# A change to a kernel

A Trainium2 kernel in raw Bass. Each change is traced through the code before it is run; then its result is given, and at the end why.

## The inputs

From the reference program:

~~~python
D_MODEL = 1024
BATCH = 1
SEQ = 512
DEPTH = 2
GRID_W = 64
CTX_LEN = 256
N_BRANCH = 4
BRANCH_W = D_MODEL // 2
GDN_HEADS = 4
GDN_DK = BRANCH_W // GDN_HEADS
GDN_DV = BRANCH_W // GDN_HEADS
GDN_CONV = 4
GDN_CHUNK = 64
HY_W = BRANCH_W
HY_ORDER = 2
HY_CONV = 3
HY_EMB = 33
HY_BANDS = (HY_EMB - 1) // 2
HY_FH = 64
HY_DECAY_TARGET = 1e-2
HY_FAST_PCT = 0.3
HY_SLOW_PCT = 1.5
HY_MIN_DECAY = math.log(HY_DECAY_TARGET) / HY_SLOW_PCT
HY_MAX_DECAY = math.log(HY_DECAY_TARGET) / HY_FAST_PCT
GQA_HEADS = 4
GQA_KV = 2
GQA_HD = BRANCH_W // GQA_HEADS
DIFF_HEADS = 4
DIFF_HD = BRANCH_W // DIFF_HEADS
DIFF_QK = DIFF_HD // 2
Q_BLOCK = 128
ROPE_THETA = 10000.0
EPS = 1e-6
ALPHA = (2.0 * DEPTH) ** 0.25
BETA = (8.0 * DEPTH) ** -0.25
N_IN = (3 * GDN_HEADS * GDN_DK + 4 * GDN_HEADS + BRANCH_W + 4 * HY_W + 2 * GQA_HEADS * GQA_HD + 2 * GQA_KV * GQA_HD
        + 4 * DIFF_HEADS * DIFF_QK + DIFF_HEADS * DIFF_HD + BRANCH_W + N_BRANCH * D_MODEL)
F32 = jnp.float32
~~~

The reference program's inputs, by name, type and shape:

~~~text
x: float32 [1, 512, 1024]
c: float32 [1, 1024]
ctx: float32 [1, 256, 1024]
c_ctx: float32 [1024]
w_ada: float32 [2, 1024, 3072]
b_ada: float32 [2, 3072]
w_in: float32 [2, 1024, 11792]
gdn_conv: float32 [2, 4, 1536]
gdn_a_log: float32 [2, 2, 4]
gdn_dt_bias: float32 [2, 2, 4]
gdn_norm: float32 [2, 128]
hy_conv: float32 [2, 3, 1536]
hy_w1: float32 [2, 33, 64]
hy_b1: float32 [2, 64]
hy_w2: float32 [2, 64, 64]
hy_b2: float32 [2, 64]
hy_w3: float32 [2, 64, 64]
hy_b3: float32 [2, 64]
hy_w4: float32 [2, 64, 2048]
hy_freq: float32 [2, 64]
hy_bias: float32 [2, 2, 512]
gqa_qn: float32 [2, 128]
gqa_kn: float32 [2, 128]
diff_lam: float32 [2, 4, 64]
diff_norm: float32 [2, 128]
w_br: float32 [2, 4, 512, 1024]
w_out: float32 [2, 1024, 1024]
ln_g: float32 [2, 1024]
ln_b: float32 [2, 1024]
~~~

## The kernel

This version passes the check below. Parts that the changes do not touch are left out, as marked.

~~~python
import math
from contextlib import ExitStack
import numpy as np
import concourse.bass as bass
from concourse import mybir
D = 1024
LAT, CTX = 512, 256
TOK = LAT + CTX
DEPTH = 2
BW = D // 2
HEADS, HD = 4, 128
KV = 2
# ... lines 13 to 17 left out
P = 128
KT = D // P
LT, CT = LAT // P, CTX // P
NT = LT + CT
# ... lines 22 to 28 left out
PAR_GC, PAR_HC, PAR_QN, PAR_KN, PAR_GN, PAR_DN, PAR_AL, PAR_DT, PAR_LAM, PAR_B, PAR_FR, NPAR = (
    0, 48, 84, 85, 86, 87, 88, 96, 104, 360, 363, 364)
C_ID, C_LE, C_GT, C_GE, C_LT, C_ONE, C_SWAP, C_EPS = range(8)
# ... lines 32 to 34 left out
ALU, ACT, AX = mybir.AluOpType, mybir.ActivationFunctionType, mybir.AxisListType
# ... lines 36 to 70 left out
    def done(self, ins, name):
        ins.then_inc(self.sems[name], 1)
        self.made[name] = self.made.get(name, 0) + 1
    def own(self, name):
        self.eng.wait_ge(self.sems[name], self.made[name])
    def step(self, ins, name):
        self.done(ins, name)
        self.own(name)
    def take(self, name, n=1):
        self.due[name] = self.due.get(name, 0) + n
        self.eng.wait_ge(self.sems[name], self.due[name])
# ... lines 82 to 90 left out
def trunk(nc, A, out):
    es = ExitStack()
    with es:
        def sb(name, shape, dt=f32, stack=es):
            return stack.enter_context(nc.sbuf_tensor("t_" + name, shape, dt))
# ... lines 96 to 118 left out
        ps = es.enter_context(nc.psum_tensor("ps", [P, 8, 512], f32))
        def slot(i):
            return ps[:, 2 * i:2 * i + 2, :].rearrange("p a b -> p (a b)")
        u_hi = sb("u_hi", [P, KT, TOK], f32r)
        with ExitStack() as m:
            u_lo = sb("u_lo", [P, KT, TOK], f32r, m)
# ... lines 125 to 130 left out
        cst = sb("cst", [P, 8, P])
        masks = sb("masks", [P, 2, LEVELS, P], u8)
        par = sb("par", [P, NPAR])
# ... lines 134 to 142 left out
        eps = cst[:, C_EPS, 0:1]
        eps128 = cst[:, C_EPS, 1:2]
# ... lines 145 to 167 left out
        with ExitStack() as m:
            qT, kT = sb("g_qT", [P, HEADS, TOK], stack=m), sb("g_kT", [P, HEADS, TOK], stack=m)
            gtok = sb("gtok", [P, NT, BW], stack=m)
            state = sb("state", [P, 2, BW], stack=m)
            ab = sb("ab", [P, NT, 16], stack=m)
            gs = sb("gs", [P, 10, NT * 8], stack=m)
            ec = sb("ec", [P, 5, NT * 8], stack=m)
            gsc = sb("gsc", [P, 4, NT * 8], stack=m)
            ssq = sb("ssq", [P, 4, NT * HEADS], stack=m)
            with ExitStack() as m2:
# ... lines 178 to 181 left out
                wab_hi, wab_lo = sb("wab_hi", [P, KT * 16], f32r, m2), sb("wab_lo", [P, KT * 16], f32r, m2)
            with ExitStack() as m2:
                grp = sb("grp", [P, 2, 7, BW], stack=m2)
        ktok = acc[:, 0:NT * BW].rearrange("p (i w) -> p i w", i=NT)
# ... lines 186 to 254 left out
        def _(sp):
# ... lines 256 to 299 left out
            for l in range(DEPTH):
# ... lines 301 to 322 left out
                sp.wait_ge(sems["ln_t"], KT * (l + 1))
# ... lines 324 to 379 left out
        def _(pe):
            ln = Lane(pe, sems)
            at, nslot, freed, owner = [0], [0], {}, {}
            def claim(*banks):
                for b in banks:
                    if b in owner:
                        name, n = owner.pop(b)
                        pe.wait_ge(sems[name], n)
            def lend(name, *banks):
                freed[name] = freed.get(name, 0) + 1
                for b in banks:
                    owner[b] = (name, freed[name])
# ... lines 392 to 400 left out
            def mm3(o, lh, ll, rh, rl, first, last):
                pe.matmul(o, lh, rh, start=first, stop=False)
                pe.matmul(o, lh, rl, start=False, stop=False)
                return pe.matmul(o, ll, rh, start=False, stop=last)
# ... lines 405 to 413 left out
            def project(full, reader):
# ... lines 415 to 423 left out
                lend(reader, 2 * i, 2 * i + 1)
            def spread(src, n, i, name, reader):
                claim(2 * i, 2 * i + 1)
# ... lines 427 to 429 left out
                lend(reader, 2 * i, 2 * i + 1)
            def network(l, i):
# ... lines 432 to 437 left out
                claim(6, 7)
# ... lines 439 to 442 left out
            def ada(l):
# ... lines 444 to 446 left out
                for n in range(6):
                    claim(n % 4)
                    for q in range(4):
                        r, _ = piece()
                        for kk in range(2):
                            k = 2 * q + kk
                            last = pe.matmul(ps[0:2, n % 4, :], cs[:, k, :], r[:, kk * 512:(kk + 1) * 512],
                                             start=k == 0, stop=k == KT - 1)
                        ln.done(last, "stream_used")
                    lend("ada_row", n % 4)
# ... lines 457 to 461 left out
                claim(4)
                for j in range(16):
                    last = pe.transpose(ps[:, 4, 2 * j:2 * j + 2], mrow[0:2, j * P:(j + 1) * P], cst[0:2, C_ID, 0:2])
                ln.done(last, "ada_t")
                lend("ada_mod", 4)
                if l:
                    network(l, 2)
            def filters(l):
# ... lines 470 to 472 left out
                def taps(x, t):
# ... lines 474 to 476 left out
                    claim(2 * i, 2 * i + 1)
# ... lines 478 to 482 left out
                    lend("f_ps", 2 * i, 2 * i + 1)
                for t in range(g[0][2]):
                    taps(0, t)
                for x, (st, t0, nt, o) in enumerate(g):
# ... lines 487 to 494 left out
            def forward(st, nt, zh, zl, reader, between=None):
                for m in range(4 if st == 0 else 1):
                    hi, lo = piece()
                    for mm in range(1 if st == 0 else 2):
                        i = nslot[0] % 2
                        nslot[0] += 1
                        claim(2 * i, 2 * i + 1)
                        for e in range(2):
                            for t in range(nt):
                                c0 = ((mm * 2 + e) * nt + t) * P
                                last = mm3(slot(i)[:, e * BW:(e + 1) * BW], hi[:, c0:c0 + P], lo[:, c0:c0 + P],
                                           zh(e, t), zl(e, t), t == 0, t == nt - 1)
                        lend(reader, 2 * i, 2 * i + 1)
# ... lines 508 to 510 left out
            def build_u(l):
                ln.take("ln_x", NT)
                for k in range(KT):
                    spread(lambda t: acc_t[:, t, k * P:(k + 1) * P], NT, k % 2, "ln_t", "ln_u")
                ln.take("ln_split", KT)
            def gdn_project(l):
                full = l == 0
                def after(j):
                    if j < 4:
                        ln.take("q_sq")
                        claim(4 + 2 * (j % 2))
                        for t in range(tiles(full)):
                            last = pe.matmul(ps[:, 4 + 2 * (j % 2), t:t + 1], gsq[:, j % 2, t * P:(t + 1) * P],
                                             ones[:, 0:1], start=True, stop=True)
                        ln.done(last, "q_sum")
                        lend("q_sum_ok", 4 + 2 * (j % 2))
# ... lines 527 to 555 stand in the diff
                def decays(t):
                    for d in range(2):
                        ln.take("g_gm")
                        claim(4 * d)
                        ln.done(pe.matmul(ps[:, 4 * d, :], cst[:, C_GE if d else C_LE, :], m_buf[:, d, :],
                                          start=True, stop=True), "g_d")
                        lend("g_ed", 4 * d)
                def k_by_k(t):
                    for d in range(2):
                        tok = slice(chunk(t, d) * P, (chunk(t, d) + 1) * P)
                        claim(4 * d)
                        ln.done(heads(4 * d, lambda h, c: kT[:, h, tok], lambda h, c: kT[:, h, tok]), "g_kk")
                        lend("g_m", 4 * d)
                def turn_m():
                    for d in range(2):
                        ln.take("g_m")
                        claim(4 * d)
                        ln.done(turn(4 * d, m_buf[:, d, :]), "g_mt")
                        lend("g_mt_ok", 4 * d)
                decays(0)
                k_by_k(0)
                turn_m()
                for t in range(NT):
                    cc = [chunk(t, d) for d in range(2)]
                    outs = [l == 0 or c < LT for c in cc]
                    for lv in range(1, LEVELS):
                        for d in range(2):
                            B = 4 * d
                            if lv == 1:
                                ln.take("g_mt_ok")
                                ln.take("g_x0")
                            else:
                                ln.take("g_x")
                            claim(B + 1)
                            ln.done(heads(B + 1, lambda h, c: grp[:, d, 2, c], lambda h, c: grp[:, d, 3, c]), "g_q")
                            lend("g_q_ok", B + 1)
                        if lv == LEVELS - 1:
                            for d in range(2):
                                tok = slice(cc[d] * P, (cc[d] + 1) * P)
                                pe.wait_ge(sems["g_s"], 11 * l + 1 + (2 * (t - 1) + d + 1 if t else 0))
                                claim(4 * d + 2)
                                ln.done(heads(4 * d + 2, lambda h, c: kT[:, h, tok], lambda h, c: state[:, d, c]),
                                        "g_ks")
                                lend("g_r", 4 * d + 2)
                            if t + 1 < NT:
                                turn_m()
                        for d in range(2):
                            B = 4 * d
                            ln.take("g_q_ok")
                            if lv > 1:
                                ln.take("g_y")
                            if lv < LEVELS - 1:
                                claim(B + 2)
                                ln.done(heads(B + 2, lambda h, c: grp[:, d, 4, c], lambda h, c: grp[:, d, 5, c]),
                                        "g_p")
                                lend("g_x", B + 2)
                            if lv <= IN_DVE:
                                lend("g_y")
                                continue
                            claim(B + 3)
                            ln.done(heads(B + 3, lambda h, c: grp[:, d, 5, c], lambda h, c: grp[:, d, 4, c]), "g_pt")
                            lend("g_y", B + 3)
                        if lv == 1:
                            for d in range(2):
                                if outs[d]:
                                    B, tok = 4 * d, slice(cc[d] * P, (cc[d] + 1) * P)
                                    claim(B + 3)
                                    ln.done(heads(B + 3, lambda h, c: qT[:, h, tok], lambda h, c: kT[:, h, tok]),
                                            "g_qk")
                                    lend("g_a", B + 3)
                        if lv == 2:
                            for d in range(2):
                                if outs[d]:
                                    ln.take("g_a")
                                    claim(4 * d)
                                    ln.done(turn(4 * d, grp[:, d, 0, :]), "g_at")
                                    lend("g_at_ok", 4 * d)
                        if lv == 3 and t + 1 < NT:
                            decays(t + 1)
                        if lv == 4 and t + 1 < NT:
                            k_by_k(t + 1)
                    for d in range(2):
                        B = 4 * d
                        ln.take("g_y")
                        ln.take("g_r")
                        claim(B + 2)
                        ln.done(heads(B + 2, lambda h, c: grp[:, d, 4, c], lambda h, c: grp[:, d, 0, c]), "g_vn")
                        lend("g_vn_ok", B + 2)
                    for d in range(2):
                        B, tok = 4 * d, slice(cc[d] * P, (cc[d] + 1) * P)
                        if outs[d]:
                            claim(B)
                            ln.done(heads(B, lambda h, c: qT[:, h, tok], lambda h, c: state[:, d, c]), "g_oi")
                            lend("g_o1", B)
                            ln.take("g_at_ok")
                        ln.take("g_vn_ok")
                        if t < NT - 1:
                            ln.take("g_ktail")
                            claim(B + 1)
                            ln.done(heads(B + 1, lambda h, c: grp[:, d, 3, c], lambda h, c: grp[:, d, 5, c]), "g_su")
                            lend("g_s", B + 1)
                        if outs[d]:
                            claim(B + 3)
                            ln.done(heads(B + 3, lambda h, c: grp[:, d, 6, c], lambda h, c: grp[:, d, 5, c]), "g_oa")
                            lend("g_o2", B + 3)
            def out_norm(l, tok):
                ln.take("on_x", tiles(l == 0))
                for h in range(HEADS):
                    spread(lambda t: tok[:, t, h * P:(h + 1) * P], tiles(l == 0), 2 + h % 2, "on_t", "on_ok")
            def merge(l):
# ... lines 666 to 669 left out
                for p in range(4):
# ... lines 671 to 673 left out
                    for dd in range(2):
                        i = 2 + dd
                        claim(2 * i, 2 * i + 1)
                        for k in range(BT):
                            for a, b in segs(full):
                                c0 = (dd * BT + k) * P
                                last = mm3(slot(i)[:, a:b], hi[:, c0:c0 + P], lo[:, c0:c0 + P],
                                           b_hi[:, k, a:b], b_lo[:, k, a:b], k == 0, k == BT - 1)
                        ln.done(last, "stream_used" if dd else "mg_br")
                        lend("mg_acc", 2 * i, 2 * i + 1)
            def hyena(l):
# ... lines 685 to 691 left out
                for o in range(2):
# ... lines 693 to 698 left out
                    for st, t0, nt in streams(l):
# ... lines 700 to 702 left out
                        claim(4, 5, 6, 7)
                        for q in range(4 if st == 0 else 1):
                            hi, lo = piece()
                            for mm in range(1 if st == 0 else 2):
                                m = q if st == 0 else mm
                                ln.take("hy_y")
                                for j in range(4):
                                    for e in range(2):
                                        c0 = (mm * 2 + e) * w
                                        last = mm3(ps[:, 4 + j, 0:w], y_hi[:, m, e, j * P:(j + 1) * P],
# ... lines 713 to 715 left out
                        for j in range(4):
                            lend("hy_inv", 4 + j)
# ... lines 718 to 720 left out
            def attend(l, diff):
                full = l == 0
                nqk = 8 if diff else 6
                def after(j):
# ... lines 725 to 729 left out
                    claim(6)
                    ln.done(pe.matmul(ps[:, 6, :], swap, pT[:, j % 2, 0:LAT], start=True, stop=True), "at_sw")
                    if diff:
                        lend("at_qk", 6)
                        return
                    ln.take("at_sq")
                    if j < 4:
                        claim(7)
# ... lines 738 to 741 left out
                        lend("at_qk", 6, 7)
# ... lines 743 to 856 left out
        def _(act):
# ... lines 858 to 875 left out
            def run(o, i, f, **kw):
                return act.activation(o, i, f, **kw)
# ... lines 878 to 883 left out
            def deviation():
                ln.take("ln_var")
                ln.done(run(rstd[:, :], mv[:, :, 1], ACT.Sqrt, bias=eps), "ln_sd")
# ... lines 887 to 904 left out
            def filters(l):
                for st, t0, nt, o in groups(l):
                    for m in range(4 if st == 0 else 1):
                        pieces_used()
                        for mm in range(1 if st == 0 else 2):
# ... lines 910 to 913 left out
                            ln.step(run(hstage[:, n % 2, :], s, ACT.Copy, scale=1.0 / (nt * P)), "f_stage")
# ... lines 915 to 919 left out
            def build_u(l):
                for k in range(KT):
                    ln.take("ln_t")
                    ln.lag("ln_split", 2)
                    for r, (a, b) in enumerate(segs(True)):
                        last = run(uf[:, k % 2, a:b], slot(k % 2)[:, a:b], ACT.Identity,
                                   scale=mod[:, 8 + k, r:r + 1], bias=mod[:, k, r:r + 1])
                    ln.done(last, "ln_u")
            def gdn_project(l):
                def tok(j):
                    if j < 4:
                        return
                    h, dst = j % 4, ktok if j < 8 else vtok
                    ln.take("kv_t")
                    ln.done(run(dst[:, :, h * P:(h + 1) * P],
                                slot(2 + j % 2)[:, 0:TOK].rearrange("p (t c) -> p t c", t=NT), ACT.Copy), "kv_tok")
                for j in range(12):
                    w = width(l == 0 or j >= 4)
                    pieces_used()
                    s = next_slot()
                    ln.done(run(gcv[:, j % 2, 0:w], s[:, 0:w], ACT.Copy, scale=par[:, 4 * j + 1:4 * j + 2]), "cv_tap")
                    ln.take("cv_done")
                    if j < 4:
                        ln.step(run(qT[:, j, 0:w], gcv[:, j % 2, 0:w], ACT.Silu), "act_step")
                        ln.lag("q_sum", 2)
                        ln.done(run(gsq[:, j % 2, 0:w], qT[:, j, 0:w], ACT.Square), "q_sq")
# ... lines 946 to 964 stand in the diff
                        ln.take("g_d")
                        ln.done(run(grp[:, d, 1, :], ps[:, 4 * d, :], ACT.Exp), "g_ed")
                def turned_m():
                    for d in range(2):
                        ln.take("g_mt")
                        ln.done(run(grp[:, d, 2, :], ps[:, 4 * d, :], ACT.Copy), "g_mt_ok")
                decays()
                turned_m()
                for t in range(NT):
                    outs = [l == 0 or chunk(t, d) < LT for d in range(2)]
                    for lv in range(1, LEVELS):
                        for d in range(2):
                            ln.take("g_q")
                            ln.done(run(grp[:, d, 5, :], ps[:, 4 * d + 1, :], ACT.Copy), "g_q_ok")
                        if lv == 2:
                            for d in range(2):
                                if outs[d]:
                                    ln.take("g_at")
                                    ln.done(run(grp[:, d, 6, :], ps[:, 4 * d, :], ACT.Copy), "g_at_ok")
                        if lv == 3 and t + 1 < NT:
                            decays()
                        if lv == LEVELS - 1 and t + 1 < NT:
                            turned_m()
                    for d in range(2):
                        ln.take("g_vn")
                        ln.done(run(grp[:, d, 5, :], ps[:, 4 * d + 2, :], ACT.Copy), "g_vn_ok")
            def out_norm(l, ss, w):
                n = HEADS * tiles(l == 0)
                ln.take("on_ss")
                ln.done(run(ss[:, 1, 0:n], ss[:, 0, 0:n], ACT.Sqrt, scale=1.0 / HD, bias=eps), "on_sd")
                for h in range(HEADS):
                    ln.take("on_t")
                    ln.done(run(oT[:, h, 0:width(l == 0)], slot(2 + h % 2)[:, 0:width(l == 0)], ACT.Copy, scale=w),
                            "on_ok")
            def merge(l):
# ... lines 1000 to 1007 left out
                for p in range(4):
                    for dd in range(2):
# ... lines 1010 to 1012 left out
                        ln.done(run(sg[:, dd, 0:w], s[:, 0:w], ACT.Sigmoid), "mg_sg")
                    pieces_used(1)
            def conv_tap(l, ftile, j, last=False):
# ... lines 1016 to 1023 left out
                ln.done(run(hcv[:, j % 2, 0:w], s[:, 0:w], ACT.Copy, scale=par[:, c:c + 1]), "cv_tap")
# ... lines 1025 to 1045 left out
            def attend(l, diff):
                nqk, nv = (8, 4) if diff else (6, 2)
                def late(j):
# ... lines 1049 to 1054 left out
                    elif not diff and j >= 4:
                        ln.take("at_sum")
                        act.wait_ge(sems["at_qk"], qk0 + j)
                        ln.done(run(atok[:, 1:3, :].rearrange("p a b -> p (a b)")[:, 0:TOK], slot(2)[:, 0:TOK],
                                    ACT.Sqrt, scale=1.0 / HD, bias=eps), "at_rs")
# ... lines 1060 to 1092 left out
                def exps(n):
# ... lines 1094 to 1097 left out
                    for c in range(nh):
# ... lines 1099 to 1101 left out
                        ln.done(run(prob[:, i % (2 * nh), 0:nk], slot(i % 2)[:, 0:nk], ACT.Exp, scale=sc,
                                    bias=amx[:, 0, 4 + i % 4:5 + i % 4], accum_out=amx[:, 1, i % 4:i % 4 + 1]), "at_exp")
# ... lines 1104 to 1156 left out
        def _(dve):
# ... lines 1158 to 1164 left out
            def tt(o, a, b, op):
                return dve.tensor_tensor(o, a, b, op)
            def ts(o, a, s1, s2, op0, op1=None):
                if op1 is None:
                    return dve.tensor_scalar(o, a, s1, None, op0)
                return dve.tensor_scalar(o, a, s1, s2, op0, op1)
            def stt(o, a, s, b, op0, op1):
                return dve.scalar_tensor_tensor(out=o, in0=a, scalar=s, in1=b, op0=op0, op1=op1)
            def step(ins):
                ln.step(ins, "dve_step")
# ... lines 1175 to 1203 left out
            def rows_turned():
# ... lines 1205 to 1209 left out
                ln.done(ts(mod[:, 8:16, :], t[:, 8:16, :], 1.0, None, ALU.add), "ada_mod")
            def stats(i):
                layer_stats(acc_t[:, i, :], bst[:, i, :, :], mv[:, i, :], "ln_var" if i == NT - 1 else "dve_step")
            def normed():
                ln.take("ln_sd")
                step(dve.reciprocal(rstd[:, :], rstd[:, :]))
                for i in range(NT):
                    ln.done(ts(acc_t[:, i, :], acc_t[:, i, :], mv[:, i, 0:1], rstd[:, i:i + 1], ALU.subtract, ALU.mult),
# ... lines 1218 to 1261 left out
            def filters(l):
# ... lines 1263 to 1265 left out
                for x, (st, t0, nt, o) in enumerate(g):
# ... lines 1267 to 1269 left out
                    for t in range(nt):
# ... lines 1271 to 1277 left out
                        tt(sdf[:, 0, :], hfb[:, 0, :], hfb[:, 1, :], ALU.add)
                        step(tt(sdf[:, 1, :], hfb[:, 0, :], hfb[:, 1, :], ALU.subtract))
                        if t == 0:
                            step(tt(sdf[0:1, 0, :], sdf[0:1, 0, :], hyb[:, o * BW:(o + 1) * BW], ALU.add))
# ... lines 1282 to 1287 left out
            def build_u(l):
                for k in range(KT):
                    ln.take("ln_u")
                    split(uf[:, k % 2, :], u_hi[:, k, :], u_lo[:, k, :], "ln_split")
            def conv(s, cv, full, taps, c0, signal):
                ln.take("cv_tap")
                todo = [(a, b, x) for x in range(taps) if x != 1 for a, b in segs(full)]
                for n, (a, b, x) in enumerate(todo):
                    w = par[:, c0 + x:c0 + x + 1]
                    if x == 0:
                        ins = stt(cv[:, a + 1:b], s[:, a:b - 1], w, cv[:, a + 1:b], ALU.mult, ALU.add)
                    else:
                        ins = stt(cv[:, a:b - x + 1], s[:, a + x - 1:b], w, cv[:, a:b - x + 1], ALU.mult, ALU.add)
# ... lines 1301 to 1304 left out
            def gdn_project(l):
                full = l == 0
                dve.wait_ge(sems["ld_ab"], 16 * (l + 1))
                step(dve.memset(ssq[:, 0, :], 1.0))
                split(wab[:, :], wab_hi[:, :], wab_lo[:, :], "ab_w")
                def late(j):
                    if j < 4:
                        ln.take("q_sum")
# ... lines 1313 to 1354 stand in the diff
                ln.take("cum_exp")
                for d in range(2):
                    def dirs(x):
                        return x.rearrange("p (t d h) -> p t d h", t=NT, d=2)[:, :, d, :]
                    up = dirs(ec[:, 2 * d, :])
                    rq = ssq[:, 2, :].rearrange("p (t h) -> p t h", t=NT)
                    step(tt(dirs(gsc[:, 2, :]), up, rq, ALU.mult))
                    step(ts(dirs(gsc[:, 3, :]), up, -1.0, None, ALU.mult))
            def gdn_scan(l):
                g9 = gs[:, 9, :]
                def log_decays(t, d):
                    c = chunk(t, d)
                    m = cst[:, C_LT if d else C_GT, :]
                    for h in range(HEADS):
                        i = c * 8 + d * 4 + h
                        last = ts(m_buf[:, d, h * P:(h + 1) * P], m, g9[:, i:i + 1], None, ALU.mult)
                    ln.done(last, "g_gm")
                def each(f):
                    for h in range(HEADS):
                        last = f(h, slice(h * P, (h + 1) * P))
                    return last
                def m_of(t):
                    for d in range(2):
                        i0 = chunk(t, d) * 8 + d * 4
                        ln.take("g_ed")
                        ln.take("g_kk")
                        ln.step(each(lambda h, s: stt(m_buf[:, d, s], ps[:, 4 * d, s],
                                                      gsc[:, 1, i0 + h:i0 + h + 1], grp[:, d, 1, s],
                                                      ALU.mult, ALU.mult)), "g_m")
                def first_x(d):
                    x = by_head(grp[:, d, 3, :])
                    step(dve.tensor_copy(x, over_heads(ident)))
                    step(dve.copy_predicated(x, over_heads(masks[:, d, 0, :]), by_head(m_buf[:, d, :])))
                    ln.step(dve.transpose(grp[:, d, 4, :], grp[:, d, 3, :]), "g_x0")
                def results(t):
                    for d in range(2):
                        B, c = 4 * d, chunk(t, d)
                        i0 = c * 8 + d * 4
                        if l == 0 or c < LT:
                            ln.take("g_oi")
                            ln.step(each(lambda h, s: stt(gtok[:, c, s], ps[:, B, s], gsc[:, 2, i0 + h:i0 + h + 1],
                                                          gtok[:, c, s], ALU.mult, ALU.add)), "g_o1")
                            ln.take("g_oa")
                            ln.step(tt(gtok[:, c, :], ps[:, B + 3, :], gtok[:, c, :], ALU.add), "g_o2")
                for d in range(2):
                    log_decays(0, d)
                m_of(0)
                for d in range(2):
                    first_x(d)
                for t in range(NT):
                    cc = [chunk(t, d) for d in range(2)]
                    outs = [l == 0 or c < LT for c in cc]
                    if t:
                        results(t - 1)
                    for lv in range(1, LEVELS):
                        for d in range(2):
                            B = 4 * d
                            x, y = by_head(grp[:, d, 3, :]), by_head(grp[:, d, 4, :])
                            if lv < LEVELS - 1:
                                ln.take("g_p")
                                ln.step(dve.copy_predicated(x, over_heads(masks[:, d, lv, :]),
                                                            by_head(ps[:, B + 2, :])), "g_x")
                            if lv <= IN_DVE:
                                ln.step(dve.transpose(grp[:, d, 4, :], grp[:, d, 3, :]), "g_y")
                                continue
                            ln.take("g_pt")
                            ln.step(dve.copy_predicated(y, over_heads(masks[:, 1 - d, lv, :]),
                                                        by_head(ps[:, B + 3, :])), "g_y")
                        if lv == 1:
                            for d in range(2):
                                if outs[d]:
                                    B, c = 4 * d, cc[d]
                                    ln.take("g_qk")
                                    step(each(lambda h, s: stt(grp[:, d, 0, s], ps[:, B + 3, s],
                                                               ssq[:, 2, c * HEADS + h:c * HEADS + h + 1],
                                                               grp[:, d, 1, s], ALU.mult, ALU.mult)))
                                    a = by_head(grp[:, d, 0, :])
                                    ln.done(tt(a, a, over_heads(cst[:, C_LE if d else C_GE, :]), ALU.mult), "g_a")
                        if lv == 2 and t + 1 < NT:
                            for d in range(2):
                                log_decays(t + 1, d)
                        if lv == LEVELS - 2:
                            if t + 1 < NT:
                                m_of(t + 1)
                            for d in range(2):
                                c = cc[d]
                                i0 = c * 8 + d * 4
                                ln.take("g_ks")
                                step(each(lambda h, s: stt(grp[:, d, 0, s], ps[:, 4 * d + 2, s],
                                                           gsc[:, 3, i0 + h:i0 + h + 1], vtok[:, c, s],
                                                           ALU.mult, ALU.add)))
                                ln.done(each(lambda h, s: ts(grp[:, d, 0, s], grp[:, d, 0, s],
                                                             gsc[:, 0, i0 + h:i0 + h + 1], None, ALU.mult)), "g_r")
                                if t < NT - 1:
                                    ln.done(each(lambda h, s: ts(grp[:, d, 3, s], ktok[:, c, s],
                                                                 ec[:, 2 * d + 1, i0 + h:i0 + h + 1], None,
                                                                 ALU.mult)), "g_ktail")
                    if t < NT - 1:
                        for d in range(2):
                            i0 = cc[d] * 8 + d * 4
                            ln.take("g_su")
                            ln.step(each(lambda h, s: stt(state[:, d, s], state[:, d, s],
                                                          ec[:, 4, i0 + h:i0 + h + 1], ps[:, 4 * d + 1, s],
                                                          ALU.mult, ALU.add)), "g_s")
                            first_x(d)
                results(NT - 1)
            def out_norm(l, tok, ss, tmp):
                nt = tiles(l == 0)
                for i in range(nt):
                    step(tt(tmp, tok[:, i, :], tok[:, i, :], ALU.mult))
                    ins = dve.tensor_reduce(ss[:, 0, i * HEADS:(i + 1) * HEADS], by_head(tmp), AX.X, ALU.add)
# ... lines 1466 to 1470 left out
                step(dve.reciprocal(ss[:, 1, 0:nt * HEADS], ss[:, 1, 0:nt * HEADS]))
                for i in range(nt):
                    x = by_head(tok[:, i, :])
                    r = ss[:, 1, i * HEADS:(i + 1) * HEADS].unsqueeze(2).broadcast_to([P, HEADS, P])
                    ln.done(tt(x, x, r, ALU.mult), "on_x")
            def merge(l, first):
# ... lines 1477 to 1484 left out
                for p in range(4):
# ... lines 1486 to 1488 left out
                    for dd in range(2):
# ... lines 1490 to 1496 left out
                        else:
                            step(tt(yv[:, 0:w], s[:, 0:w], sg[:, dd, 0:w], ALU.mult))
                            ln.step(tt(acc_f[:, k, 0:w], acc_f[:, k, 0:w], yv[:, 0:w], ALU.add), "mg_acc")
            def hyena(l):
# ... lines 1501 to 1508 left out
                for o in range(2):
# ... lines 1510 to 1518 left out
                    for st, t0, n in streams(l):
                        nf = 4 if st == 0 else 2
                        for m in range(nf):
# ... lines 1522 to 1533 left out
                            step(tt(ht[:, 1, :], ht[:, 1, :], ht[:, 2, :], ALU.add))
# ... lines 1535 to 1544 left out
            def attend(l, diff):
# ... lines 1546 to 1551 left out
                if diff:
                    lp = par[:, PAR_LAM:PAR_LAM + 4 * DQK].rearrange("p (i c) -> p i c", i=4)
                    for i in range(2):
                        step(tt(lamt[:, :], lp[:, 2 * i, :], lp[:, 2 * i + 1, :], ALU.mult))
                        ln.step(dve.tensor_reduce(lam[:, i:i + 1], lamt[:, :], AX.X, ALU.add),
# ... lines 1557 to 1703 left out
def shape_tables():
# ... lines 1705 to 1708 left out
    cst = np.zeros((P, 8, P), f)
# ... lines 1710 to 1718 left out
    for lv in range(LEVELS):
# ... lines 1720 to 1761 left out
def lay_out(x):
    L = DEPTH
# ... lines 1764 to 1774 left out
    par = np.zeros((L, P, NPAR), np.float32)
# ... lines 1776 to 1806 left out
~~~

## The check

Each version is built for the chip and then run in the instruction-level simulator with its race detector on. The run must end, and the outputs must be finite and agree with the reference within bounds. A version can fail by a data race, a semaphore race, a deadlock, NaN or inf, wrong values, a read of memory that it has not written, or a refusal by the build. The simulator fills memory that was never written with NaN and refuses most reads of bytes that still belong to an earlier tile.

## Change 1, to the kernel above

~~~diff
--- before.py
+++ after.py
@@ -527,29 +527,30 @@
                     else:
                         ln.take("cv_silu")
                         spread(lambda t: gsl[:, j % 2, t * P:(t + 1) * P], NT, 2 + j % 2, "kv_t", "kv_tok")
+                ln.take("ab_w")
+                claim(7)
+                for t in range(NT):
+                    for k in range(KT):
+                        last = mm3(ps[:, 7, t * 16:(t + 1) * 16], u_hi[:, k, t * P:(t + 1) * P],
+                                   u_lo[:, k, t * P:(t + 1) * P], wab_hi[:, k * 16:(k + 1) * 16],
+                                   wab_lo[:, k * 16:(k + 1) * 16], k == 0, k == KT - 1)
+                ln.done(last, "ab_ps")
+                lend("ab_act", 7)
                 for j in range(12):
                     project(full or j >= 4, "cv_done")
                     if j:
                         after(j - 1)
+                    if j == 4:
+                        ln.take("ab_g")
+                        claim(5)
+                        for x, c in enumerate((C_LE, C_GT, C_GE, C_LT, C_ONE)):
+                            last = pe.matmul(ps[:, 5, 48 * x:48 * x + 48], cst[:, c, :], gs[:, 9, :], start=True, stop=True)
+                        ln.done(last, "cum_ps")
+                        lend("cum_exp", 5)
                 after(11)
-                ln.take("ab_w")
-                claim(0, 1)
-                for t in range(NT):
-                    for k in range(KT):
-                        last = mm3(ps[:, 0, t * 16:(t + 1) * 16], u_hi[:, k, t * P:(t + 1) * P],
-                                   u_lo[:, k, t * P:(t + 1) * P], wab_hi[:, k * 16:(k + 1) * 16],
-                                   wab_lo[:, k * 16:(k + 1) * 16], k == 0, k == KT - 1)
-                ln.done(last, "ab_ps")
-                lend("ab_act", 0, 1)
                 ln.take("k_norm")
                 for h in range(HEADS):
                     spread(lambda t: ktok[:, t, h * P:(h + 1) * P], NT, 1 + h % 3, "k_t", "k_t_ok")
-                ln.take("ab_g")
-                claim(0)
-                for x, c in enumerate((C_LE, C_GT, C_GE, C_LT, C_ONE)):
-                    last = pe.matmul(ps[:, 0, 48 * x:48 * x + 48], cst[:, c, :], gs[:, 9, :], start=True, stop=True)
-                ln.done(last, "cum_ps")
-                lend("cum_exp", 0)
                 ln.take("k_t_ok", HEADS)
             def gdn_scan(l):
                 freed["g_s"] = freed.get("g_s", 0) + 1
@@ -946,19 +947,24 @@
                     else:
                         ln.done(run(gsl[:, j % 2, :], gcv[:, j % 2, :], ACT.Silu), "cv_silu")
                     tok(j - 1)
+                    if j == 2:
+                        ln.take("ab_z")
+                        run(gs[:, 4, :], gs[:, 2, :], ACT.Exp, scale=-1.0)
+                        run(gs[:, 8, 0:8], par[:, PAR_AL:PAR_AL + 8], ACT.Exp)
+                        ln.done(run(gsc[:, 0, :].rearrange("p (t c) -> p t c", t=NT), ab[:, :, 8:16], ACT.Sigmoid),
+                                "ab_act")
+                    if j == 5:
+                        ln.take("cum_ps")
+                        ln.done(run(ec[:, :, :], ps[:, 5, 0:240].rearrange("p (x c) -> p x c", x=5), ACT.Exp),
+                                "cum_exp")
+                    if j == 10:
+                        ln.take("k_sum")
+                        run(ssq[:, 2, :], ssq[:, 0, :], ACT.Sqrt, scale=float(HD), bias=eps128)
+                        ln.done(run(ssq[:, 3, :], ssq[:, 1, :], ACT.Sqrt, bias=eps), "k_sd")
                 tok(11)
-                ln.take("k_sum")
-                run(ssq[:, 2, :], ssq[:, 0, :], ACT.Sqrt, scale=float(HD), bias=eps128)
-                ln.done(run(ssq[:, 3, :], ssq[:, 1, :], ACT.Sqrt, bias=eps), "k_sd")
-                ln.take("ab_z")
-                run(gs[:, 4, :], gs[:, 2, :], ACT.Exp, scale=-1.0)
-                run(gs[:, 8, 0:8], par[:, PAR_AL:PAR_AL + 8], ACT.Exp)
-                ln.done(run(gsc[:, 0, :].rearrange("p (t c) -> p t c", t=NT), ab[:, :, 8:16], ACT.Sigmoid), "ab_act")
                 for h in range(HEADS):
                     ln.take("k_t")
                     ln.done(run(kT[:, h, :], slot(1 + h % 3)[:, 0:TOK], ACT.Copy), "k_t_ok")
-                ln.take("cum_ps")
-                ln.done(run(ec[:, :, :], ps[:, 0, 0:240].rearrange("p (x c) -> p x c", x=5), ACT.Exp), "cum_exp")
             def gdn_scan(l):
                 def decays():
                     for d in range(2):
@@ -1313,42 +1319,53 @@
                         t = tiles(full)
                         dst = ssq[:, 0, :].rearrange("p (t h) -> p t h", h=HEADS)[:, 0:t, j]
                         ln.done(dve.tensor_copy(dst, ps[:, 4 + 2 * (j % 2), 0:t]), "q_sum_ok")
+                kh = ktok.rearrange("p i (h d) -> p (i h) d", h=HEADS)
+                g = [gs[:, i, :] for i in range(10)]
+                def log_decay_argument():
+                    ln.take("ab_ps")
+                    step(dve.tensor_copy(ab[:, :, :].rearrange("p t c -> p (t c)"), ps[:, 7, 0:NT * 16]))
+                    g0 = g[0].rearrange("p (t c) -> p t c", t=NT)
+                    step(tt(g0, ab[:, :, 0:8], par[:, PAR_DT:PAR_DT + 8].unsqueeze(1).broadcast_to([P, NT, 8]),
+                            ALU.add))
+                    step(ts(g[1], g[0], -1.0, None, ALU.mult))
+                    step(ts(g[3], g[0], 0.0, None, ALU.max))
+                    ln.done(tt(g[2], g[0], g[1], ALU.max), "ab_z")
+                def log_decay():
+                    ln.take("ab_act")
+                    step(ts(g[5], g[4], 2.0, None, ALU.add))
+                    step(dve.reciprocal(g[5], g[5]))
+                    step(tt(g[6], g[4], g[5], ALU.mult))
+                    step(tt(g[7], g[6], g[6], ALU.mult))
+                    step(ts(g[9], g[7], 1.0 / 19, 1.0 / 17, ALU.mult, ALU.add))
+                    for c in range(7, -1, -1):
+                        step(tt(g[9], g[9], g[7], ALU.mult))
+                        step(ts(g[9], g[9], 1.0 / (2 * c + 1), None, ALU.add))
+                    step(tt(g[9], g[9], g[6], ALU.mult))
+                    step(stt(g[9], g[9], 2.0, g[3], ALU.mult, ALU.add))
+                    ea = gs[:, 8, 0:8].unsqueeze(1).broadcast_to([P, NT, 8])
+                    g9 = g[9].rearrange("p (t c) -> p t c", t=NT)
+                    step(tt(g9, g9, ea, ALU.mult))
+                    ln.done(ts(g[9], g[9], -1.0, None, ALU.mult), "ab_g")
                 for j in range(12):
                     ln.piece()
                     conv(next_slot(), gcv[:, j % 2, :], full or j >= 4, 4, 4 * j, "cv_done")
                     if j:
                         late(j - 1)
-                ln.take("kv_tok", 8)
-                kh = ktok.rearrange("p i (h d) -> p (i h) d", h=HEADS)
-                sq = gtok[:, :, :].rearrange("p i (h d) -> p (i h) d", h=HEADS)
-                step(tt(gtok[:, :, :], ktok, ktok, ALU.mult))
-                ln.step(dve.tensor_reduce(ssq[:, 1, :], sq, AX.X, ALU.add), "k_sum")
-                ln.take("ab_ps")
-                step(dve.tensor_copy(ab[:, :, :].rearrange("p t c -> p (t c)"), ps[:, 0, 0:NT * 16]))
-                g = [gs[:, i, :] for i in range(10)]
-                g0 = g[0].rearrange("p (t c) -> p t c", t=NT)
-                step(tt(g0, ab[:, :, 0:8], par[:, PAR_DT:PAR_DT + 8].unsqueeze(1).broadcast_to([P, NT, 8]), ALU.add))
-                step(ts(g[1], g[0], -1.0, None, ALU.mult))
-                step(ts(g[3], g[0], 0.0, None, ALU.max))
-                ln.done(tt(g[2], g[0], g[1], ALU.max), "ab_z")
-                ln.take("ab_act")
-                step(ts(g[5], g[4], 2.0, None, ALU.add))
-                step(dve.reciprocal(g[5], g[5]))
-                step(tt(g[6], g[4], g[5], ALU.mult))
-                step(tt(g[7], g[6], g[6], ALU.mult))
-                step(ts(g[9], g[7], 1.0 / 19, 1.0 / 17, ALU.mult, ALU.add))
-                for c in range(7, -1, -1):
-                    step(tt(g[9], g[9], g[7], ALU.mult))
-                    step(ts(g[9], g[9], 1.0 / (2 * c + 1), None, ALU.add))
-                step(tt(g[9], g[9], g[6], ALU.mult))
-                step(stt(g[9], g[9], 2.0, g[3], ALU.mult, ALU.add))
-                ea = gs[:, 8, 0:8].unsqueeze(1).broadcast_to([P, NT, 8])
-                g9 = g[9].rearrange("p (t c) -> p t c", t=NT)
-                step(tt(g9, g9, ea, ALU.mult))
-                ln.take("k_sd")
-                step(dve.reciprocal(ssq[:, 2:4, :], ssq[:, 2:4, :]))
-                ln.done(tt(kh, kh, ssq[:, 3, :].unsqueeze(2).broadcast_to([P, NT * HEADS, P]), ALU.mult), "k_norm")
-                ln.done(ts(g[9], g[9], -1.0, None, ALU.mult), "ab_g")
+                    if j == 1:
+                        log_decay_argument()
+                    if j == 3:
+                        log_decay()
+                    if j == 9:
+                        ln.take("kv_tok", 4)
+                        step(tt(gtok[:, :, :], ktok, ktok, ALU.mult))
+                        sq = gtok[:, :, :].rearrange("p i (h d) -> p (i h) d", h=HEADS)
+                        ln.step(dve.tensor_reduce(ssq[:, 1, :], sq, AX.X, ALU.add), "k_sum")
+                    if j == 11:
+                        ln.take("k_sd")
+                        step(dve.reciprocal(ssq[:, 2:4, :], ssq[:, 2:4, :]))
+                        ln.done(tt(kh, kh, ssq[:, 3, :].unsqueeze(2).broadcast_to([P, NT * HEADS, P]), ALU.mult),
+                                "k_norm")
+                ln.take("kv_tok", 4)
                 step(ts(gsc[:, 1, :], gsc[:, 0, :], -1.0, None, ALU.mult))
                 step(dve.memset(gtok[:, :, :], 0.0))
                 ln.step(dve.memset(state[:, :, :], 0.0), "g_s")
~~~

### Trace

1. Hunks in order.
- PE, before the loop: the `ab` projection moves ahead of `for j in range(12)`, from bank 0 to bank 7 (`ab_w`, `ab_ps`, lent to `ab_act`).
- PE, at `j == 4`: the five cumulative matmuls move into the loop after `after(3)`, from bank 0 to bank 5 (`ab_g`, `cum_ps`, lent to `cum_exp`).
- PE, after the loop: both old blocks go, while `k_norm` and the kT spreads stay.
- ACT: the `ab_z`/`ab_act` block moves to `j == 2`, the `cum_ps`/`cum_exp` block to `j == 5`, and the `k_sum`/`k_sd` block to `j == 10`. Each sits after `tok(j - 1)`.
- DVE: `log_decay_argument` runs at j=1, `log_decay` at j=3, the k squares at j=9 and the k norm at j=11. `kv_tok` is taken as 4 + 4.

2. Does the early `ab` block on bank 7 have its inputs? `wab_hi` and `wab_lo` are split by DVE before its loop (`split(..., "ab_w")`), and PE takes `ab_w`. `u_hi` and `u_lo` are complete by `ln.take("ln_split", KT)` in `build_u`. `claim(7)` waits for whichever reader last borrowed bank 7. The 96 columns of `t * 16` fit in the 512 of a bank.

3. Who else uses bank 7 while `ab` is there? The q sums use `4 + 2 * (j % 2)`, so banks 4 and 6. The first spread to reach 7 is `after(5)`, slot 3, banks 6 and 7. Its claim waits for `ab_act`. ACT gives that after `ab_z`, and DVE gives `ab_z` after its copy out of bank 7. The chain covers the DVE read.

4. Can the `ab_z`/`ab_act` exchange stall?
- DVE j=1: `conv`, then `late(0)` takes `q_sum` 1, which PE makes in `after(0)` at its j=1. Then `ab_ps` is taken (made before the loop) and `ab_z` is signalled.
- ACT j=2: `tok(1)` returns at `if j < 4`, so `ab_z` is reached and `ab_act` is signalled.
- DVE j=2 needs ACT's `cv_tap`, which ACT gives before its `ab_z` wait. DVE j=3 runs `late(2)`, which takes `q_sum` 3 from PE j=3, then takes `ab_act` and makes `ab_g`.

No cycle appears. In the same DVE code, dependent results in `log_decay` go through `step`, and the final negate signals `ab_g`.

5. PE at j=4: `project` runs on slot 0 or 1, banks 0 to 3. `after(3)` takes `q_sq` 4 and uses bank 6. Then `ln.take("ab_g")` is met by DVE j=3. `claim(5)` waits only for an earlier borrower, and the matmuls fill columns 0 to 239. `lend("cum_exp", 5)` records `owner[5] = ("cum_exp", 1)` in layer 0, since `freed["cum_exp"]` goes from 0 to 1.

6. What is the next claim of bank 5 on PE? At PE j=5, after `project(True, "cv_done")`, comes `after(4)`. Its argument is 4, so the else branch runs: `ln.take("cv_silu")`, then `spread(..., NT, 2 + j % 2, "kv_t", "kv_tok")` with i = 2. `spread` opens with `claim(2 * i, 2 * i + 1)`, which is `claim(4, 5)`. Bank 5 pops ("cum_exp", 1), so PE executes a wait for `cum_exp` >= 1 before any transpose of this spread.

7. When does ACT raise `cum_exp` to 1?
- ACT j=4: the tap copy, `cv_done`, the Silu into `gsl` with `cv_silu` 1, then `tok(3)`, which returns.
- ACT j=5: the tap copy, `cv_done`, Silu with `cv_silu` 2, then `tok(4)`. The argument 4 is not below 4, so it executes `ln.take("kv_t")`, the first of the layer, a wait for `kv_t` >= 1. Only after that call does `if j == 5:` take `cum_ps` and run the Exp that signals `cum_exp`.

8. Could `kv_t` reach 1 without that PE wait? The printed code passes the name `kv_t` only to the `gdn_project` spread, and the first such spread is the one in step 6. The body of `spread` after its claim is left out, but the claim is its first printed line. The signal that its caller names therefore comes behind the `cum_exp` wait in PE's stream. So PE waits for `cum_exp` 1, and ACT stands at `kv_t` 1 in front of the instruction that makes it. Each engine has one instruction stream, so neither wait can be passed over.

9. Is the meeting point reached on every schedule? `cum_ps` is made by PE before project 5, so nothing holds it. Project 5 feeds ACT's tap copy; DVE j=4 and j=5 run `conv` and give `cv_done`, and `late(3)` takes `q_sum` 4 from PE j=4. Both PE and ACT then arrive at the waits of steps 6 and 7. DVE goes on to j=6 and likely stops for a tap that ACT never issues. No other engine signals `cum_exp` or `kv_t` in the printed lines. Timing does not enter into it.

10. Remaining places, briefly. The k squares at DVE j=9 take `kv_tok` 4, which covers ACT's `tok(4)` to `tok(7)`, the four k heads. `tok(7)` falls in ACT j=8, so that wait could be met. `k_sum` at ACT j=10 follows from it, and `k_sd` at DVE j=11 follows that. `k_norm` writes `ktok` after all four k copies, while `tok(8)` to `tok(11)` write `vtok`. The second take of 4 brings the total to 8. The five Exp outputs keep the old 240-column layout on bank 5. There is no added SBUF allocation, and `ps[:, 7, ...]` and `ps[:, 5, ...]` are read by DVE and ACT only, which the PSUM page allows.

11. Does anything fail earlier than step 8? Before PE j=5 the new accesses are bank 7, covered in step 3, bank 5, whose only reader is ACT after `cum_ps`, and the `gs`/`ab` work, ordered by `ab_z`, `ab_act` and `ab_g`. The two leading ACT Exp instructions write `gs` rows 4 and 8 with no increment of their own; the third carries `ab_act`. The Trainium skill (ScalarE/VectorE queues, "PSUM — Partial Sum Buffer") calls this queue strict FIFO, and that adjacency existed before. No race is found there.

12. Weighing. The cycle is PE `claim(4, 5)` on `cum_exp` against ACT `tok(4)` on `kv_t`, in layer 0, certain on every schedule. Nothing found precedes it. The forecast is a deadlock in the first `gdn_project`, at j=5.

Verdict before the run: it deadlocks (chance of passing: 3 in 100).

### Result

The version deadlocked.

~~~text
DeadlockException: Deadlock detected!
simulate(): machine quiescent with 32 timeline(s) still parked — deadlock:
  core 0 I-165: parked on SemWait { wait: SyncWait { sync_type: semaphore, id: 102, ant_name: Some("w_ready"), wait_mode: sem_ge_imm, wait_value: Some(20), wait_reg: None }, receive_overhead_ns: 0 }
  core 0 I-19195: parked on SemWait { wait: SyncWait { sync_type: semaphore, id: 132, ant_name: Some("kv_t"), wait_mode: sem_ge_imm, wait_value: Some(1), wait_reg: None }, receive_overhead_ns: 8 }
  core 0 I-22240: parked on SemWait { wait: SyncWait { sync_type: semaphore, id: 100, ant_name: Some("stream_used"), wait_mode: sem_ge_imm, wait_value: Some(41), wait_reg: None }, receive_overhead_ns: 11 }
  core 0 I-2450: parked on SemWait { wait: SyncWait { sync_type: semaphore, id: 145, ant_name: Some("cum_exp"), wait_mode: sem_ge_imm, wait_value: Some(1), wait_reg: None }, receive_overhead_ns: 29 }
[cut]
~~~

## Trying a fix

Steps 6 to 8 found this: PE is parked in claim(4, 5) on cum_exp 1, ACT in tok(4) on kv_t 1. A repair must put the cum_exp Exp before tok(4). ACT's j == 4 pass does so, since tok(3) returns, and keeps every PSUM bank unchanged.

~~~diff
--- before.py
+++ after.py
@@ -954,5 +954,5 @@
                         ln.done(run(gsc[:, 0, :].rearrange("p (t c) -> p t c", t=NT), ab[:, :, 8:16], ACT.Sigmoid),
                                 "ab_act")
-                    if j == 5:
+                    if j == 4:
                         ln.take("cum_ps")
                         ln.done(run(ec[:, :, :], ps[:, 5, 0:240].rearrange("p (x c) -> p x c", x=5), ACT.Exp),
~~~

At j = 4 ACT has issued the tap and cv_silu 1 before it waits for cum_ps. PE needs only q_sq 4 and ab_g, both made from ACT work up to j = 3, so cum_ps arrives, cum_exp follows and claim(4, 5) opens before tok(4). The new wait closes no cycle in the printed lines. The remaining risk is a later exchange, such as k_sum and k_sd, or a left-out line that the deadlock hid. Chance of passing: 88 in 100.

The patched version passed the check.

The run confirms that releasing `cum_exp` at j=4 cures the deadlock and that nothing behind it fails the check; the patched version was not run on a chip. ACT's j=5 tap copy now stands behind `cum_ps`. "PE needs only q_sq 4 and ab_g" is false: `claim(4 + 2 * (j % 2))` in `after(3)` also waits for `q_sum_ok` 2, which DVE gives at j=2. Placing the Exp before `tok(4)` at j=5 would open the same claim (not run). "A repair must put the cum_exp Exp before tok(4)" is also too strong: with the five sums in bank 7, the next claim of their bank is that of `after(5)`, which stands behind the spread of `after(4)`, so `tok(4)` would get `kv_t` 1 with the Exp still at j=5 (not run).

## Why change 1 failed

The rule comes from the code: `claim` emits `pe.wait_ge` in PE's own stream, so a release must not stand behind a wait on what the claimant makes later. Before the change both cumulative blocks stood after all `kv_t` spreads and after `tok(11)`. The overview page of the Trainium skill gives each engine its own instruction stream, synchronised only through semaphores, so a chip would hang too (not run).

The trace in hindsight. The forecast of a deadlock was right, and steps 6 to 8 decided it. The message confirms both awaited values.

Two places are weaker than they sound. Step 9's "stops for a tap that ACT never issues" names the wrong wait: DVE calls `ln.piece()` before `conv`, and the message's wait for `stream_used` 41 is the one of that call at j=6, which PE's project 6 would have met. Step 11 rests partly on "that adjacency existed before", which proves no completion order for the two unsignalled Exp writes. The patched version leaves both lines as they were and passed, so the race detector found no fault in them; that says nothing of a chip.

To carry over. When work that borrows a PSUM bank is moved, find the next claim of that bank and check that the reader's release stands, in its own engine's order, before any wait that depends, directly or through another engine, on what the claimant produces after that claim.
